# A change to a kernel

A Trainium2 kernel in raw Bass. Each change is traced through the code before it is run; then its result is given, and at the end why.

## The inputs

From the reference program:

~~~python
D_MODEL = 1024
BATCH = 1
SEQ = 512
DEPTH = 1
CHUNK = 64
POOL_WIDTH = 1024
POOL_WINDOWS = (2, 4, 8, 16)
POOL_GROUPS = len(POOL_WINDOWS)
POOL_GROUP_WIDTH = POOL_WIDTH // POOL_GROUPS
HGRN_WIDTH = 1024
HGRN_EXPAND = 128
HGRN_HEADS = HGRN_WIDTH // HGRN_EXPAND
HGRN_HEAD_V = HGRN_WIDTH // HGRN_HEADS
MIX_WIDTH = POOL_WIDTH + HGRN_WIDTH
IN_WIDTH = 2 * POOL_WIDTH + 4 * HGRN_WIDTH
EPS = 1e-6
GRID_W = 64
CTX_LEN = 256
D_MIX = D_MODEL
C_CONV = D_MIX // 2
CONV_K = 31
N_HEADS = 8
QK_NOPE = 64
QK_ROPE = 32
V_DIM = 64
Q_LORA = 384
KV_LORA = 256
D_FF = 2816
FFN_K = 3
Q_BLOCK = 128
ROPE_THETA = 10000.0
LN_EPS = 1e-5
ALPHA = (2 * DEPTH) ** 0.25
BETA = (8 * DEPTH) ** -0.25
D_IN = 2 * C_CONV + Q_LORA + KV_LORA + QK_ROPE
SOFTMAX_SCALE = (QK_NOPE + QK_ROPE) ** -0.5
_drawn_inputs = setup_inputs
def setup_inputs(seed=0):
    out = dict(first_inputs(seed))
    for name, value in second_inputs(seed + 1).items():
        if name != "x":
            out[name + "_2"] = value
    return out
def setup_inputs(seed=0):
    import zlib
    import numpy as np
    out = dict(_drawn_inputs(seed))
    spreads = {}
    factors = {'ada_b': 4.357,
     'pool_scale': 5.366,
     'hgrn_norm_w': 4.186,
     'norm_post_w': 3.524,
     'ctx_2': 7.958,
     'b_ada_2': 3.485,
     'conv_dw_b_2': 8.0,
     'conv_ln_g_2': 7.4,
     'conv_ln_b_2': 40.026,
     'q_norm_g_2': 8.0,
     'kv_norm_g_2': 8.0,
     'b_o_2': 5.389,
     'ln1_b_2': 2.683,
     'ffn_dw_b_2': 8.0,
     'b_down_2': 5.698,
     'ln2_b_2': 2.823}
    for name, (base, spread) in spreads.items():
        noise = np.random.default_rng([zlib.crc32(name.encode()), seed]).standard_normal(out[name].shape)
        drawn = base * np.exp(spread * noise) if base else spread * noise
        out[name] = __import__('jax').numpy.asarray(drawn.astype(out[name].dtype))
    for name, factor in factors.items():
        out[name] = (out[name] * factor).astype(out[name].dtype)
    return out
~~~

## The kernel

This version passes the check below. Parts that the changes do not touch are left out, as marked.

~~~python
import numpy as np
from contextlib import ExitStack
import concourse.bass as bass
from concourse import mybir
F32 = mybir.dt.float32
F32R = mybir.dt.float32r
U8 = mybir.dt.uint8
ALU = mybir.AluOpType
ACTF = mybir.ActivationFunctionType
AX = mybir.AxisListType
MUL, ADD, SUB = ALU.mult, ALU.add, ALU.subtract
S = 512
# ... lines 13 to 17 left out
NCTX = 256
NKEY = NCTX + S
# ... lines 20 to 102 left out
        self.handle, self.n, self.at = handle, 0, {}
# ... lines 104 to 106 left out
    def then_inc(self, sem, *names, by=1):
        sem.n += by
        for name in names:
            if self.ins is None:
                assert name not in sem.at, name
                sem.at[name] = sem.n
            assert sem.at[name] == sem.n, name
        if self.ins is not None:
            self.ins.then_inc(sem.handle, by)
        return self
class Eng:
    def __init__(self, e):
        self.e, self.seen = e, {}
    def wait_ge(self, sem, name=None):
        if self.e is None:
            return
        if isinstance(sem, tuple):
            if name is not None:
                having = [z for z in sem if name in z.at]
                assert having, name
                for z in having:
                    self.wait_ge(z, name)
            return
        value = sem.n if name is None else sem.at[name]
        if self.seen.get(id(sem), 0) < value:
            self.e.wait_ge(sem.handle, value)
            self.seen[id(sem)] = value
# ... lines 134 to 139 left out
    def mm(self, o, l, r, start, stop, skip=False):
        return self.put(lambda e: e.matmul(o, l, r, start=start, stop=stop, skip_group_check=skip))
    def mm3(self, o, lh, ll, rh, rl, first, last, skip=False):
        self.mm(o, lh, rh, first, False, skip)
        self.mm(o, lh, rl, False, False, skip)
        return self.mm(o, ll, rh, False, last, skip)
    def tr(self, o, i, idn):
        return self.put(lambda e: e.transpose(o, i, idn))
    def act(self, o, i, f, bias=0.0, scale=1.0, acc=None):
        if acc is not None:
            return self.put(lambda e: e.activation(o, i, f, bias=bias, scale=scale, accum_out=acc))
        if f == ACTF.Copy:
            return self.put(lambda e: e.activation(o, i, f))
        return self.put(lambda e: e.activation(o, i, f, bias=bias, scale=scale))
    def copy(self, o, i):
        return self.act(o, i, ACTF.Copy)
    def tt(self, o, a, b, op):
        return self.put(lambda e: e.tensor_tensor(o, a, b, op))
# ... lines 158 to 163 left out
    def dot(self, o, a, b, op, acc, scale=1.0, init=0.0):
# ... lines 165 to 168 left out
    def memset(self, o, v):
        return self.put(lambda e: e.memset(o, v))
# ... lines 171 to 184 left out
    def take(self, name, at=None):
# ... lines 186 to 191 left out
    def of(self, name):
        return self.bufs[self.no.get(name, 0)]
# ... lines 194 to 241 left out
class Sems:
    def __init__(self, nc, ctx):
# ... lines 244 to 253 left out
        self.p_sm = sem("p_sm")
        self.a_w, self.v_w = sem("a_w"), sem("v_w")
        self.a_ev, self.v_ev = sem("a_ev"), sem("v_ev")
        self.a_ax, self.v_ax = sem("a_ax"), sem("v_ax")
        self.a_h, self.v_h = sem("a_h"), sem("v_h")
        self.v_ada = sem("v_ada")
        self.a_s, self.v_s, self.g_s = sem("a_s"), sem("v_s"), sem("g_s")
# ... lines 261 to 265 left out
def vars_of(sems):
    out = []
    for z in (sems.par, sems.idn, sems.msk, sems.cs, sems.c, sems.x, sems.ctx, sems.crow, sems.out, sems.vec, sems.row, sems.raw, sems.early, sems.p_blk, sems.p_sm,
              sems.a_w, sems.v_w, sems.a_ev, sems.v_ev, sems.a_ax, sems.v_ax, sems.a_h, sems.v_h, sems.v_ada,
              sems.a_s, sems.v_s, sems.g_s, sems.v_st, sems.a_st, sems.g_acc, sems.g_cv, sems.v_cv, sems.a_cv, sems.added):
# ... lines 271 to 276 left out
def build_in(nc, ctx, A, out, consts, masks):
    def sb(name, shape, dt=F32, c=ctx):
        return c.enter_context(nc.sbuf_tensor(name, shape, dt))
    S_ = Sems(nc, ctx)
    EV, AX = (S_.a_ev, S_.v_ev), (S_.a_ax, S_.v_ax, S_.v_s, S_.v_h)
    IDN = sb("IDN", [128, 128])
# ... lines 283 to 298 left out
    main, aux = Banks(bank[0:4]), Banks(bank[4:8])
# ... lines 300 to 312 left out
    LB, LT, OML, BX = newcols(8), newcols(8), newcols(8), newcols(4)
    A1, G1, BG, BD, LC = newcols(8), newcols(8), newcols(8), newcols(8), newcols(32)
    SC1, SC2, SC1C, A2, B2 = newcols(8), newcols(8), newcols(8), newcols(8), newcols(8)
    CST, EPSC, NM = newcols(8), newcols(1), newcols(12)
# ... lines 317 to 333 left out
    HB = sb("HB", [128, 10, S], F32, c1)
    GP = sb("GP", [128, 2, S], F32, c1)
    AT = sb("AT", [128, S], F32, c1)
    KDT = sb("KDT", [128, S], F32, c1)
    E0 = sb("E0", [128, S], F32, c1)
    Q0 = sb("Q0", [128, S], F32, c1)
    QM = [Q0[:, :], E0[:, :]]
    SS = sb("SS", [128, 7, 128], F32, c1)
    XR = [PTA[:, 512 * i:512 * i + 512] for i in range(3)] + [sb("XR3", [128, S], F32, c1)[:, :]]
    UP = [UPA[:, i * (16 + S):(i + 1) * (16 + S)] for i in range(3)]
    XT = XL
    ROW = {"c": GP[:, :, :].rearrange("p a n -> p (a n)"), "cc": XT[:, 6:8, :].rearrange("p a n -> p (a n)"),
           "c2": CR2[:, :]}
# ... lines 347 to 359 left out
    c2 = ExitStack()
    FRONT = 7728
    XC = sb("XC", [128, 2, D], F32, c2)
    sb("XCP", [128, FRONT - 6144], F32, c2)
    HCH = sb("HCH", [128, 8, NCTX], F32R, c2)
    HCL = sb("HCL", [128, 8, NCTX], F32R, c2)
    c2.close()
# ... lines 367 to 373 stand in the diff
    sb("KP", [128, FRONT - 7680], F32, c2)
    CH = sb("CH", [128, 6, 512], F32R, c2)
    CL = sb("CL", [128, 6, 512], F32R, c2)
    VP = sb("VP", [128, 4, S + 30], F32, c2)
    CV = sb("CV", [128, 4, S], F32, c2)
    CS = sb("CS", [128, NKEY], F32, c2)
    lat = ExitStack()
    CQ = sb("CQ", [128, 3, S], F32, lat)
    CKV = sb("CKV", [128, 2, NKEY], F32, lat)
    KR = sb("KR", [128, NKEY], F32, lat)
    lat.close()
    VG = sb("VG", [128, 6, 768], F32, c2)
    CKH, CKL = (z[:, 3:6, :].rearrange("p a n -> p (a n)").rearrange("p (k n) -> p k n", n=NKEY) for z in (CH, CL))
    PR = [PTA[:, 512 * i:512 * i + 512] for i in range(3)]
    RCP = SCT[:, 48:56]
# ... lines 389 to 392 left out
    c2.close()
# ... lines 394 to 399 left out
    AH = sb("AH", [128, 22, S], F32R, c3)
    AL = sb("AL", [128, 22, S], F32R, c3)
    YG = [PTA[:, 512 * i:512 * i + 512] for i in range(3)] + [sb("YG3", [128, S], F32, c3)[:, :]]
    c3.close()
# ... lines 404 to 409 stand in the diff
    LM, LV, LR, LT2 = (LC[:, 16 + 4 * i:20 + 4 * i] for i in range(4))
    def raw_of(n):
        kind, i = place(n)[0]
        return EARLY[:, i, :] if kind == "early" else RAW[i]
# ... lines 414 to 416 left out
    def js(j):
        return slice(j * 128, (j + 1) * 128)
# ... lines 419 to 437 left out
    def y_bank(i, h):
        return main.of(("y", i, h)) if ("y", i, h) in main.no else aux.of(("y", i, h))
    def oy_bank(i, h):
        return main.of(("oy", i, h)) if h == 0 else aux.of(("oy", i, h))
    def tr_bank(q):
        return (main.of(q), S_.a_ev) if q in main.no else (aux.of(q), S_.a_ax)
    def halves_of(l, *tiles):
        return [z.rearrange("p (n b) -> p n b", b=1 << l) for z in tiles]
    def tap(i, b):
        return col("ffn_dw_w_2", 44 * i + b)
    CONV_AT = {"75a": 2, "75b": 4, "76": 3, "78": 3, "79": 3, "81": 2, "82": 2, "83": 6, "84": 6, "85": 6, "86": 2, "86b": 2}
# ... lines 449 to 456 stand in the diff
        if h == 7:
            return 29 + t if t < 2 else None
        return None if at is None else 8 + 3 * h + at
# ... lines 460 to 483 left out
        at = 48 if p == "end" or j == 3 else 2 if isinstance(p, str) else 6 * p[0] + p[1] + 2
# ... lines 485 to 489 left out
        at = [(h, tick_of(nb, t) - 16 * h) for h in range(8) if -8 <= tick_of(nb, t) - 16 * h < 23]
        return [(h, s if h else HEAD0.get(s, s)) for h, s in at if h or HEAD0.get(s, s) is not None]
    def sp_prog(e):
# ... lines 493 to 509 left out
        for n in range(len(LAY)):
            fetch(n)
            if n == to_x2:
                sp.wait_ge(S_.v_ax, ("dg", 7))
                sp.wait_ge(S_.v_h, ("mix", 3))
                for i in range(2):
                    sp.dma(XT2[:, 2 * i:2 * i + 2, :], xtok[:, 2 * i:2 * i + 2, :]).then_inc(S_.x[2 + i], "x2", by=16)
            if n == to_ctx:
                sp.wait_ge(S_.p_blk, B_OUT + 5)
                sp.wait_ge(S_.v_h, ("d", 0, 1))
# ... lines 520 to 526 left out
    def pool_prog(e):
        g = Eng(e)
        def power(o, i, n, name):
            g.tt(o, i, NPOW[:, 0:n], ALU.pow).then_inc(S_.g_s, name)
        def clear(h):
            g.wait_ge(*((S_.p_sm, ("kv", h - 1)) if h else (S_.v_h, ("h", 3))))
            g.memset(AT[:, :], 0.0).then_inc(S_.g_s, ("at0", h))
        def total(h, l):
# ... lines 535 to 539 left out
            else:
                g.wait_ge(S_.g_s, ("tot", h, l - 1))
            if l == 8 and h > 1:
                g.wait_ge(S_.v_s, ("ss", h - 2))
            g.tt(totals(h, l), f[:, :, 0:1].rearrange("p n b -> p (n b)"), f[:, :, 1:2].rearrange("p n b -> p (n b)"), MUL)\
                .then_inc(S_.g_s, ("tot", h, l))
# ... lines 546 to 559 left out
        g.memset(ONES[:, :], 1.0).then_inc(S_.g_s, "ones")
        g.memset(EPSC, EPS2)
        g.memset(NPOW[:, :], -0.5).then_inc(S_.g_s, "npow")
        g.wait_ge(S_.g_s, "npow")
        g.wait_ge(S_.v_s, "xv")
        power(sct(0)[:, 4:8], sct(0)[:, 8:12], 4, "xd")
        for u in UP:
            g.memset(u[:, 0:16], 0.0).then_inc(S_.g_s)
# ... lines 568 to 573 left out
        def pool_adds(p, m):
# ... lines 575 to 577 left out
            if was:
                g.wait_ge(S_.v_h, was)
            for i in range(p + 1):
                d, dst = 1 << i, UP[1 + i % 2]
                if i:
                    g.wait_ge(S_.g_s)
                op = g.tt(dst[:, 16:], src[:, 16:], src[:, 16 - d:528 - d], ADD)
                op.then_inc(S_.g_s, ("us", p, m) if i == p else ("us", p, m, i))
# ... lines 586 to 609 left out
        g.memset(VP[:, :, S + 15:S + 30], 0.0).then_inc(S_.g_s, "vp")
        g.wait_ge(S_.v_ax, "rk")
        power(RS[:, 8:14], RS[:, 0:6], 6, "prk")
        g.wait_ge(S_.v_ax, "rq")
# ... lines 614 to 626 stand in the diff
        for j in (2, 1):
            g.wait_ge(S_.v_cv, ("cv", 0))
            g.wait_ge(S_.v_cv, ("cv", j))
            g.tt(DG[:, :], DG[:, :] if j < 2 else CV[:, 0, :], CV[:, j, :], ADD).then_inc(S_.g_cv, ("n1", j))
# ... lines 631 to 640 left out
    def act_prog(e):
        a = Eng(e)
        def split(nb):
# ... lines 644 to 650 left out
            a.copy(WH[nb % NW][:, lo_:size], raw_of(n)[:, at + lo_:at + size]).then_inc(S_.a_w, nb)
# ... lines 652 to 654 left out
        def hgrn(h, step):
            Vb, Kb, Bb, Qb, Gb = head_bufs(h)
            if step == -6:
                a.wait_ge(S_.p_sm, ("vt", h))
                a.copy(Vb, aux.of(("vt", h))).then_inc(S_.a_ax, ("vt", h))
            if -3 <= step < 4:
# ... lines 661 to 666 left out
                a.copy(Xv[:, :, 0:half], Kv[:, :, 0:half]).then_inc(S_.a_s, ("xk", h, l))
                a.wait_ge(S_.v_s, ("uq", h, l))
                a.copy(Xv[:, :, half:blk], Qv[:, :, half:blk]).then_inc(S_.a_s, ("xq", h, l))
            elif step == 6:
# ... lines 671 to 673 left out
                a.copy(KDT[:, :], aux.of(("kt", h))).then_inc(S_.a_ax, ("kt", h))
# ... lines 675 to 679 left out
            elif step == 16:
                a.wait_ge(S_.g_s, ("pow", h))
                a.wait_ge(S_.v_h, ("h", 7))
                for j in range(4):
                    op = a.act(XT[:, h, js(j)], aux.of(("o", h))[:, js(j)], ACTF.Identity, scale=sct(h % 2)[:, 4 + j:5 + j])
                op.then_inc(S_.a_ax, ("o", h))
# ... lines 686 to 689 left out
        def gates(h):
            Vb, Kb, Bb, Qb, Gb = head_bufs(h)
            a.act(Kb, main.of(("z", h, 1)), ACTF.Sigmoid).then_inc(S_.a_ev, ("z", h, 1))
# ... lines 693 to 695 left out
            a.act(Kb, Kb, ACTF.Identity, bias=OML[:, h:h + 1], scale=LT[:, h:h + 1]).then_inc(S_.a_s, ("k", h))
        def head(h, b):
# ... lines 698 to 702 left out
            if b == 0:
                a.copy(Vb, z).then_inc(S_.a_ev, ("z", h, b))
            elif b == 1:
                gates(h)
            elif b == 2:
                a.copy(Qb, z).then_inc(S_.a_ev, ("z", h, b))
# ... lines 709 to 714 left out
        a.dma(IDN[:, :], consts[:, 0:128]).then_inc(S_.idn, "idn", by=16)
        a.wait_ge(S_.g_s, "npow")
        a.act(NM[:, 9:10], NPOW[:, 0:1], ACTF.Silu)
        def x_squares(i):
            a.wait_ge(S_.x[i // 2], "x")
            a.act(NORM2[i // 2], XLT[:, i, :], ACTF.Square, scale=2.0 ** -5, acc=sct(0)[:, i:i + 1]).then_inc(S_.a_s, ("xsq", i))
# ... lines 721 to 728 left out
        for i in range(4):
            a.wait_ge(S_.g_s, "xd")
            a.wait_ge(S_.v_s, ("xsq", 3))
            a.act(XLT[:, i, :], XLT[:, i, :], ACTF.Identity, scale=sct(0)[:, 4 + i:5 + i]).then_inc(S_.a_s, ("xs", i))
        def modulated(k):
            a.wait_ge(S_.p_sm, ("xh", k))
            a.wait_ge(S_.v_s, ("a1", k // 2))
            a.act(U[k], aux.of(("xh", k)), ACTF.Identity, bias=M1[:, k:k + 1], scale=A1[:, k:k + 1]).then_inc(S_.a_ax, ("xh", k))
        def h_high(k):
            a.wait_ge(S_.a_ax, ("xh", k))
            a.copy(HH[:, k, :], U[k]).then_inc(S_.a_h, ("h", k))
# ... lines 740 to 762 left out
        a.wait_ge(S_.v_h, ("h", 7))
        a.dma(ROW["cc"], A["rows"][:, D:2 * D]).then_inc(S_.crow, by=16)
        a.dma(ROW["c2"], A["rows"][:, 2 * D:3 * D]).then_inc(S_.crow, "cr", by=16)
# ... lines 766 to 770 left out
        a.copy(head_bufs(0)[4], main.of(("z", 0, 3))).then_inc(S_.a_ev, ("z", 0, 3))
# ... lines 772 to 776 left out
        for h in range(1, 8):
            for b in range(4):
                recur(4 * h + b)
                if h == 1 and b == 0:
# ... lines 781 to 786 left out
                    a.act(ROW["c2"], ROW["c2"], ACTF.Silu).then_inc(S_.a_s, "c2")
# ... lines 788 to 852 left out
        def y_squares(i, h):
# ... lines 854 to 856 left out
            a.act(XR[3], y_bank(i, h), ACTF.Square, scale=2.0 ** -5, acc=FY2[:, 4 * h + i:4 * h + i + 1])\
                .then_inc(S_.a_ev if ("y", i, h) in main.no else S_.a_ax, ("y", i, h))
            a.act(Q0[:, :], XLT[:, i, hs], ACTF.Square, scale=2.0 ** -5, acc=FE[:, 4 * h + i:4 * h + i + 1])\
                .then_inc(S_.a_st, ("gy2", i, h))
        def h_tile(stage, k, c, bias, scale):
# ... lines 862 to 864 left out
            if stage == "h2" and k == 0:
                a.wait_ge(S_.v_h, ("hc", 7))
            if (8 * c + k) >= 6:
                a.wait_ge(S_.v_h, (stage, (k - 6) % 8, c if k >= 6 else 0))
            bk, read = tr_bank(q)
            a.act(tscr(k, c), bk[:, 256 * (k % 2):256 * (k % 2) + 256], ACTF.Identity, bias=bias[:, k:k + 1],
                  scale=scale[:, k:k + 1]).then_inc(read, (stage, k, c), *[q] * (k % 2))
            a.wait_ge(read)
            a.copy(MH[:, k, cs], tscr(k, c)).then_inc(S_.a_h, (stage, k, c))
# ... lines 874 to 878 left out
        def vectors_out(name, n, rows, dst, done):
            a.wait_ge(S_.p_sm, name)
            a.copy(rows[0:8, 0:128 * n], aux.of(name)[0:8, 0:128 * n]).then_inc(S_.a_ax, name)
            a.wait_ge(S_.a_ax, name)
            a.dma(dst.rearrange("n (j p) -> j n p", p=128), rows[0:8, 0:128 * n].rearrange("j (n p) -> j n p", p=128))\
                .then_inc(S_.vec, done, by=16)
        for nb in range(B_OUT, B_OUT + 14):
# ... lines 886 to 900 left out
            elif nb in (B_OUT + 6, B_OUT + 7):
                i = nb - B_OUT - 6
                if i == 0:
                    a.wait_ge(S_.ctx, "ctx")
                    a.wait_ge(S_.v_h, ("mix", 1))
                    a.wait_ge(S_.v_s, ("ss", 7))
                a.wait_ge(S_.a_st)
                a.act(PTA[:, 0:D], XC[:, i, :], ACTF.Identity, scale=2.0 ** -10, acc=CST[:, i:i + 1]).then_inc(S_.a_st)
# ... lines 909 to 923 left out
        def ctx_tile(k):
# ... lines 925 to 929 left out
            if k > 5:
                a.wait_ge(S_.v_h, ("hc", k - 6))
            a.act(tscr(k, 0), (main if k < 6 else aux).of(name)[:, 256 * (k % 2):256 * (k % 2) + 256], ACTF.Identity,
                  bias=MC[:, k:k + 1], scale=SC1C[:, k:k + 1])\
                .then_inc(S_.a_ev if k < 6 else S_.a_ax, ("hctile", k), *[name] * (k % 2))
        def ctx_high(k):
            a.wait_ge(S_.a_ev if k < 6 else S_.a_ax, ("hctile", k))
            a.wait_ge(S_.p_blk, B_OUT + 13)
            a.copy(HCH[:, k, :], tscr(k, 0)).then_inc(S_.a_h, ("hc", k))
# ... lines 939 to 963 left out
        for k in range(8):
            h_tile("h2", k, 1, M2, SC1)
            if k == 3:
                a.wait_ge(S_.p_sm, "kvc")
                a.wait_ge(S_.v_s, ("x1", 3))
                a.copy(CKV[:, :, 0:NCTX], main.of("kvc")[:, :].rearrange("p (m n) -> p m n", m=2)).then_inc(S_.a_ev, "kvc")
        def glu(j, nb):
            a.wait_ge(S_.p_blk, nb + 1)
            a.wait_ge(S_.g_s, "vp")
            a.act(VP[:, j, 15:15 + S], main.of(("u2", j, 1)), ACTF.Sigmoid).then_inc(S_.a_ev, ("u2", j, 1))
        def tap_product(k):
            x, w = VP[:, ADDED, k:k + S], col("conv_dw_w_2", 4 * k + ADDED)
            if k == 0:
                a.wait_ge(S_.v_ev, ("u2", ADDED, 0))
                a.act(CV[:, ADDED, :], x, ACTF.Identity, bias=col("conv_dw_b_2", ADDED), scale=w).then_inc(S_.a_cv, ("prod", k))
# ... lines 979 to 984 left out
            a.act(product_of(k), x, ACTF.Identity, scale=w).then_inc(S_.a_cv, ("prod", k))
        a.dma(CS[:, :], consts[:, 704:704 + NKEY]).then_inc(S_.cs, "cs", by=16)
        split(76)
        a.wait_ge(S_.p_blk, 74)
        a.copy(CKV[:, 0, NCTX:NKEY], main.of(("kv", 0))).then_inc(S_.a_ev, ("kv", 0))
        a.wait_ge(S_.a_ev)
        a.wait_ge(S_.v_h, ("h2", 7, 1))
        a.act(PTA[:, 0:NKEY], CKV[:, 0, :], ACTF.Square).then_inc(S_.a_s, ("kvq", 0))
# ... lines 993 to 996 left out
        a.copy(CKV[:, 1, NCTX:NKEY], main.of(("kv", 1))).then_inc(S_.a_ev, ("kv", 1))
        a.wait_ge(S_.a_ev)
        a.act(PTA[:, NKEY:2 * NKEY], CKV[:, 1, :], ACTF.Square).then_inc(S_.a_s, ("kvq", 1))
        split(80)
        def latent(m):
            split(77 + m + NW)
            a.wait_ge(S_.p_blk, 77 + m)
            a.copy(CQ[:, m, :], main.of(("cq", m))).then_inc(S_.a_ev, ("cq", m))
# ... lines 1005 to 1010 left out
        latent(1)
        for i, (lo, hi) in enumerate(((0, 512), (512, NKEY))):
            for m in range(2):
# ... lines 1014 to 1021 stand in the diff
            a.copy(KH[i][64:128, :], KR[64:128, :]).then_inc(S_.a_h, ("kr", i))
        split(84)
        split(85)
        glu(1, 80)
        for m in range(3):
            a.wait_ge(S_.v_s, ("cqn", 0))
            a.copy(CH[:, m, :], CQ[:, m, :]).then_inc(S_.a_h, ("cq", m))
# ... lines 1029 to 1040 left out
        def key_high(h):
            for part, (lo, hi) in enumerate(((NCTX, NKEY), (0, NCTX))):
                a.wait_ge(S_.p_blk, KEY_BLOCK[h // 2])
                if h > 2:
                    a.wait_ge(S_.p_sm, ("s", h - 3, 5))
                z = main.of(("k", h // 2, part))
# ... lines 1047 to 1053 stand in the diff
        def value_tiles(g, q):
            if q < 2:
                a.wait_ge(S_.p_sm, ("v", g, q))
            else:
                a.wait_ge(S_.p_blk, VALUE_BLOCK[g])
            a.wait_ge(S_.v_h, ("cq", 2))
            a.wait_ge(S_.v_h, ("kr", 2))
            z = main.of(("v", g, q))
            for i in range(2):
                op = a.copy(VGs[:, 2 * q + i, 2 * g:2 * g + 2, 0:3:2, :],
                            z[:, 256 * i:256 * i + 256].rearrange("p (a s n) -> p a s n", a=2, s=2))
            op.then_inc(S_.a_ev, ("v", g, q))
# ... lines 1066 to 1074 stand in the diff
            if s > 4:
                a.wait_ge(S_.p_sm, ("o", (s - 5) // 6, (s - 5) % 6 // 3))
            else:
                a.wait_ge(S_.p_blk, 85)
            a.act(PR[s % 5], main.of(("s", h, t)), ACTF.Exp, scale=SCALE).then_inc(S_.a_ev, ("s", h, t))
        def values_out(h):
            o, z, p = OTS[h // 2 % 2], aux.of(("ov", h)), h // 2
# ... lines 1082 to 1084 left out
            for i in range(4):
                c = 65 * i + h % 2
                op = a.act(o[:, 128 * i + 64 * (h % 2):128 * i + 64 * (h % 2) + 64], z[:, c:c + 64], ACTF.Identity,
                           scale=RCP[:, 4 * (h % 2) + i:4 * (h % 2) + i + 1])
            op.then_inc(S_.a_ax, ("ov", h))
        def pair_high(p):
            a.wait_ge(S_.p_sm, ("ot", p))
            a.copy(MH[:, 4 + p, :], aux.of(("ot", p))).then_inc(S_.a_h, ("m", 4 + p))
# ... lines 1093 to 1097 left out
        a.act(ONESR, IDN[:, :], ACTF.Identity, bias=1.0, scale=0.0).then_inc(S_.a_s, "onesr")
# ... lines 1099 to 1103 left out
        a.act(NM[:, 8:9], NPOW[:, 0:1], ACTF.Exp).then_inc(S_.a_s)
# ... lines 1105 to 1110 left out
        split(93)
        query_high(1)
        for h in range(8):
            for t in range(6):
# ... lines 1115 to 1120 stand in the diff
                    maxima(h + 1, t - 1)
                if product_at(h, t):
                    tap_product(product_at(h, t))
                if t == 0 and h % 2 and h < 6:
# ... lines 1125 to 1156 left out
        a.act(VP[:, 2, 0:512], VP[:, 2, 0:512], ACTF.Ln, bias=EPSC).then_inc(S_.a_s)
        a.wait_ge(S_.a_s)
        a.act(VP[:, 2, 0:512], VP[:, 2, 0:512], ACTF.Exp, scale=-0.5).then_inc(S_.a_s, "crs")
        for j in range(4):
# ... lines 1161 to 1164 left out
            a.copy(MH[:, j, :], CV[:, j, :]).then_inc(S_.a_h, ("m", j))
# ... lines 1166 to 1190 left out
        for j in range(22):
            ys = [YG[(2 * j + m) % 4] for m in range(2)]
            for m in range(2):
# ... lines 1194 to 1197 left out
                if j < 2:
                    a.wait_ge(S_.v_h, ("h3", 7, 1))
                else:
                    a.wait_ge(*((S_.v_s, ("gv", j - 2)) if m else (S_.v_h, ("f", j - 2))))
                a.act(ys[m], main.of(("up", j, m)), ACTF.Identity, bias=col("ffn_dw_b_2", 22 * m + j),
                      scale=tap(1, 22 * m + j)).then_inc(S_.a_s, ("up", j, m))
            a.wait_ge(S_.v_ev, ("up", j, 0))
            a.act(ys[0], ys[0], ACTF.Silu).then_inc(S_.a_s, ("gs", j))
            a.wait_ge(S_.v_s, ("gv", j))
            a.copy(AH[:, j, :], ys[0]).then_inc(S_.a_h, ("f", j))
# ... lines 1208 to 1218 left out
        for c in range(2):
# ... lines 1220 to 1222 left out
            a.act(YG[3][:, 0:256], XLT[:, 3, cs], ACTF.Square, scale=2.0 ** -5, acc=LAST[:, 4 + c:5 + c]).then_inc(S_.a_st, ("f", "q3", c))
    def dve_prog(e):
        v = Eng(e)
        def split(nb):
# ... lines 1227 to 1231 left out
            v.tt(WL[i][:, lo_:size], raw_of(n)[:, at + lo_:at + size], WH[i][:, lo_:size].bitcast(F32), SUB).then_inc(S_.v_w, nb)
# ... lines 1233 to 1235 left out
        def dot(n, i, vec):
            _, name, j = LAY[n]
            w = raw_of(n)[:, D * i:D * i + D]
            dst, bias = (M1, "ada_b") if name == "ada_w" else (MC if vec == "cc" else M2, "b_ada_2")
            v.wait_ge(raw_sem(n), n)
            v.wait_ge(S_.a_s, "c" if vec == "c" else "c2")
# ... lines 1242 to 1254 left out
        def lo(dst, src, hi, ready, name):
            v.wait_ge(S_.a_h, ready)
            v.tt(dst, src, hi.bitcast(F32), SUB).then_inc(S_.v_h, name)
        def x_squares(i):
            v.wait_ge(S_.x[i // 2], "x")
            v.dot(NORM2[2], XLT[:, i, :], XLT[:, i, :], MUL, sct(0)[:, i:i + 1], scale=1.0 / D).then_inc(S_.v_s, ("xsq", i))
# ... lines 1261 to 1263 left out
        v.tt(LT, hlb, hlb, SUB).then_inc(S_.v_s, "lt")
# ... lines 1265 to 1291 left out
        v.tt(LB, LT, LT, SUB).then_inc(S_.v_s)
# ... lines 1293 to 1468 left out
        for nb in range(B_OUT, B_OUT + 14):
# ... lines 1470 to 1495 left out
            if nb in (B_OUT + 11, B_OUT + 12):
                for i in ((0, 1) if nb == B_OUT + 11 else (2, 3)):
                    v.wait_ge(S_.v_st)
                    v.dot(XSQ2, XT2[:, i, :], XT2[:, i, :], MUL, BX[:, i:i + 1], scale=1.0 / D).then_inc(S_.v_st, ("bx", i))
# ... lines 1500 to 1511 left out
        def before_second(c):
            cs = slice(2 * c, 2 * c + 2)
            vy, mg, me, md, mx, ry, mm, ex, sq, bx = (z[:, cs] for z in (VY, MG, ME, MD, MX, RY, MM, EX, SQ2, BX))
            v.wait_ge(S_.g_s, ("ry", c))
# ... lines 1516 to 1529 left out
            v.tt(ex, ex, sq, SUB).then_inc(S_.v_s, ("ex", c))
        def after_second(c):
            cs = slice(2 * c, 2 * c + 2)
            v.wait_ge(S_.g_s, ("rr", c))
# ... lines 1534 to 1571 left out
        def conv(place):
            for j, k in CONV[place]:
                if k == 0:
                    if j == 3:
                        v.wait_ge(S_.vec, "g2")
                    v.wait_ge(S_.v_ev, ("u2", j, 0))
# ... lines 1578 to 1582 left out
        def glu(j, nb):
            v.wait_ge(S_.a_ev, ("u2", j, 1))
            v.wait_ge(S_.p_blk, nb)
            v.tt(VP[:, j, 15:15 + S], VP[:, j, 15:15 + S], main.of(("u2", j, 0)), MUL).then_inc(S_.v_ev, ("u2", j, 0))
        def roped(part):
# ... lines 1588 to 1592 left out
            v.tt(KR[64:96, lo_:hi], z[64:96, 0:n], CS[64:96, lo_:hi], MUL).then_inc(S_.v_ev, ("kr", part))
            v.wait_ge(S_.v_ev, ("kr", part))
            v.tt(KR[64:96, lo_:hi], KR[64:96, lo_:hi], TMPQ[64:96, 0:n], ADD).then_inc(S_.v_s, ("kr", part))
            v.wait_ge(S_.v_s, ("kr", part))
# ... lines 1597 to 1605 left out
        v.tt(PTA[:, 0:NKEY], PTA[:, 0:NKEY], PTA[:, NKEY:2 * NKEY], ADD).then_inc(S_.v_s, "kva")
# ... lines 1607 to 1609 left out
        v.ts(RS[:, 0:6], aux.of("rk")[:, 0:6], 1.0 / 256, EPS2, MUL, ADD).then_inc(S_.v_ax, "rk")
        roped(0)
        v.wait_ge(S_.g_s, "prk")
# ... lines 1613 to 1634 left out
        for i in range(3):
            v.wait_ge(S_.a_h, ("kr", i))
            v.tt(KL[i][64:128, :], KR[64:128, :], KH[i][64:128, :].bitcast(F32), SUB).then_inc(S_.v_h, ("kr", i))
            if i == 0:
                v.wait_ge(S_.p_sm, "rq")
                v.ts(sct(0)[:, 0:4], aux.of("rq")[:, 0:4], 1.0 / 384, EPS2, MUL, ADD).then_inc(S_.v_ax, "rq")
        v.wait_ge(S_.g_s, "prq")
# ... lines 1642 to 1646 left out
        for m in range(3):
            op = v.stt(CQ[:, m, :], CQ[:, m, :], col("q_norm_g_2", m), aux.of("rqd"), MUL, MUL)
# ... lines 1649 to 1652 left out
        for m in range(3):
            lo(CL[:, m, :], CQ[:, m, :], CH[:, m, :], ("cq", m), ("cq", m))
# ... lines 1655 to 1659 left out
        split(88)
        conv("85")
        split(89)
        glu(3, 84)
# ... lines 1664 to 1674 stand in the diff
                z = main.of(("k", h // 2, part))[64 * (h % 2):64 * (h % 2) + 64, 0:hi - lo_]
                v.tt(KL[h % 3][0:64, lo_:hi], z, KH[h % 3][0:64, lo_:hi].bitcast(F32), SUB)\
                    .then_inc(S_.v_ev, *[("k", h // 2, part)] * (h % 2), *[("kl", h)] * part)
        def maxima(h, j):
            c = 4 * (h % 2) + j
            v.wait_ge(S_.p_sm, ("mx", h, j))
            if h > 1:
                v.wait_ge(S_.a_s, ("dgr", h - 2, j))
            v.maxneg(NM[:, c:c + 1], PB[2 + (j % 2 if h == 0 else 0)][:, 0:NKEY]).then_inc(S_.v_ax, ("mx", h, j), ("mx2", h, j))
        def divisors(h):
            c = 64 * (1 - h % 2)
            z = aux.of(("ov", h))[:, 0:260].rearrange("p (i n) -> p i n", n=65)[:, :, c:c + 1].rearrange("p i n -> p (i n)")
            v.wait_ge(S_.p_sm, ("o", h, 1))
            if h > 1:
                v.wait_ge(S_.a_ax, ("ov", h - 2))
            v.recip(RCP[:, 4 * (h % 2):4 * (h % 2) + 4], z).then_inc(S_.v_s, ("rcp", h))
        def pair_low(p):
            v.wait_ge(S_.a_h, ("m", 4 + p))
# ... lines 1693 to 1699 stand in the diff
        maxima(0, 0)
        maxima(0, 1)
        maxima(0, 2)
        split(92)
# ... lines 1704 to 1710 stand in the diff
                if t == 0 and h % 2 and h < 6:
                    key_low(h + 1)
                if t == 0 and h:
                    divisors(h - 1)
# ... lines 1715 to 1718 left out
                if t == 3 and h < 6:
                    query(h + 2)
                if t == 4 and h < 7:
                    maxima(h + 1, 3)
# ... lines 1723 to 1730 stand in the diff
                    split(QUERY_BLOCK[h + 2] + NW)
                if t == 5 and h == 2:
                    split(VALUE_BLOCK[1] + NW)
# ... lines 1734 to 1742 left out
        v.ts(cm, aux.of("cvs"), 1.0 / 512, None, MUL).then_inc(S_.v_ax, "cvs")
# ... lines 1744 to 1747 left out
        v.stt(cv_, aux.of("cvq"), 1.0 / 512, cv_, MUL, SUB).then_inc(S_.v_ax, "cvq")
        for j in range(4):
            v.tt(CV[:, j, :], CV[:, j, :], cm, SUB).then_inc(S_.v_cv, ("cc", j))
        v.wait_ge(S_.a_s, "crs")
        for j in range(4):
            v.wait_ge(S_.v_cv, ("cc", j))
            v.tt(CV[:, j, :], CV[:, j, :], cv_, MUL).then_inc(S_.v_cv, ("cn", j))
            if j:
                lo(ML[:, j - 1, :], CV[:, j - 1, :], MH[:, j - 1, :], ("m", j - 1), ("m", j - 1))
        v.wait_ge(S_.v_cv)
        v.wait_ge(S_.a_h, ("m", 3))
        v.tt(ML[:, 3, :], CV[:, 3, :], MH[:, 3, :].bitcast(F32), SUB).then_inc(S_.v_h, ("m", 3))
        def residual(stage, i, h, z, gate, x):
            hs = slice(512 * h, 512 * h + 512)
            done = S_.v_ax if h == (stage == "o") else S_.v_ev
# ... lines 1763 to 1767 left out
        def ln_cols(stage, lo_, hi):
# ... lines 1769 to 1779 left out
            v.tt(var, var, q, SUB).then_inc(S_.v_s, (stage, "v", lo_))
        def ln_apply(lo_, hi):
            cs = slice(lo_, hi)
            v.wait_ge(S_.g_s, ("o", "pow", lo_))
# ... lines 1784 to 1822 left out
        for j in range(22):
            ys = [YG[(2 * j + m) % 4] for m in range(2)]
            for m in range(2):
# ... lines 1826 to 1830 left out
                v.stt(y[:, 1:S], z[:, 0:S - 1], tap(0, 22 * m + j), y[:, 1:S], MUL, ADD).then_inc(S_.v_s, ("dw", j, m))
                v.wait_ge(S_.v_s, ("dw", j, m))
                v.stt(y[:, 0:S - 1], z[:, 1:S], tap(2, 22 * m + j), y[:, 0:S - 1], MUL, ADD)\
                    .then_inc(S_.v_ev, ("up", j, m))
            v.wait_ge(S_.a_s, ("gs", j))
            v.wait_ge(S_.v_ev, ("up", j, 1))
# ... lines 1837 to 1841 left out
        def last_half(c):
# ... lines 1843 to 1846 left out
            v.tt(x, z, gate[:, cs], MUL).then_inc(S_.v_ev)
            v.wait_ge(S_.v_ev)
# ... lines 1849 to 1865 left out
        def f_first(i):
            for c in range(2):
# ... lines 1868 to 1870 left out
                v.stt(XLT[:, i, cs], XLT[:, i, cs], LM[:, i:i + 1], row_of["ln2_g_2"][:, cs], SUB, MUL)                    .then_inc(S_.v_s, ("fg", i, c))
        def f_second(i):
            for c in range(2):
                cs = slice(512 * c, 512 * c + 512)
                v.wait_ge(S_.g_s, ("f", "pow", i))
# ... lines 1876 to 1878 left out
        for nb in range(B_DOWN, len(BLOCKS) - NW):
# ... lines 1880 to 1886 left out
            if nb == B_DOWN + 10:
                v.wait_ge(S_.v_h, ("f", 21))
# ... lines 1889 to 1902 left out
    def pe_prog(e):
        pe = Eng(e)
        def take(name, at=None):
# ... lines 1906 to 1909 left out
        def take_aux(name, at=None):
            bk = aux.take(name, at)
            if aux.before(name) is not None:
                pe.wait_ge(AX, aux.before(name))
            return bk
        def sums(bk, src, n, c, first=None, last=True, skip=False):
# ... lines 1916 to 1919 left out
        def spread(name, src, n, ready, bk=None):
# ... lines 1921 to 1923 left out
        def tiles(bk, nb, xh, xl, ks, nk, tick=None, first=True, last=True, ready=None, sem=None, w=128, part=None,
                  order=None):
# ... lines 1926 to 2007 left out
        def hgrn(h, step):
# ... lines 2009 to 2047 left out
            elif step == 9:
# ... lines 2049 to 2051 left out
                pe.wait_ge(S_.a_ax, ("vt", h))
                pe.wait_ge(S_.v_ax, ("in", h, 6))
                pe.wait_ge(S_.v_ev, ("s7", h))
# ... lines 2055 to 2057 left out
                pe.wait_ge(S_.a_ax, ("kt", h))
# ... lines 2059 to 2067 left out
            elif step == 18:
                bk = take_aux(("dg", h), 0)
                pe.wait_ge(S_.a_ax, ("o", h))
# ... lines 2071 to 2129 left out
        at = aux.no[("y", 3, 0)]
# ... lines 2131 to 2162 left out
        def halves(first, names, stage, turn):
            bks = [take(name) for name in names]
            for c in range(2):
                cs = slice(256 * c, 256 * c + 256)
                for k in range(8):
                    pe.wait_ge(S_.v_h, (stage, k, c))
# ... lines 2169 to 2181 left out
        ybk = [aux.no[("y", i, 1)] for i in (1, 2, 3)]
        turn_tiles("h2", 0, XLT, "x1", {0: ybk[0], 1: at, 2: ybk[1]})
        bk = take("kvc")
        for m in range(2):
            if m:
                turn_tiles("h2", 0, XLT, "x1", {3: ybk[0]})
            tiles(bk[:, NCTX * m:NCTX * m + NCTX], 74 + m, hch, hcl, (), 8, ready=lambda k: ("hc", k), part="kvc" if m else False)
# ... lines 2189 to 2191 left out
        tiles(take(("kr", 0)), 76, hh, hl, (), 8, part=False)
        tiles(take(("kr", 1))[:, 0:NCTX], 76, hch, hcl, (), 8)
        take_aux("g2t")
        pe.wait_ge(S_.v_ada, ("w_ada_2", 47, "c2"))
        pe.wait_ge(S_.v_s, "bd")
        turned("g2t", M2[:, 16:24], BG, M2[:, 40:48], BD)
        def tick(k):
            if k == 1:
                bk = take_aux("rk")
# ... lines 2201 to 2208 left out
        def tick(k):
            if k == 4:
                bk = take_aux("rq")
                pe.wait_ge(S_.v_s, ("qa", 2))
                sums(bk, TMP, 4, 0).then_inc(S_.p_sm, "rq")
        tiles(take(("u2", 1, 0)), 80, hh, hl, range(8), 8, tick)
        tiles(take(("u2", 1, 1)), 81, hh, hl, range(8), 8, lambda k: spread("rqd", DG, 4, "rqd") if k == 3 else None)
        for nb in range(82, 86):
            tiles(take(("u2", (nb - 78) // 2, nb % 2)), nb, hh, hl, (), 8)
# ... lines 2218 to 2225 stand in the diff
        def value_tiles(g, q, at=None):
            nb = VALUE_BLOCK[g]
            wh, wl = WH[nb % NW], WL[nb % NW]
            bk = take(("v", g, q), at)
            pe.wait_ge(S_.v_w, nb)
            for t in (2 * q, 2 * q + 1):
                for k in range(2):
                    cs = slice(256 * k, 256 * k + 256)
                    op = pe.mm3(bk[:, 256 * (t % 2):256 * (t % 2) + 256], CKH[:, k, js(t)], CKL[:, k, js(t)], wh[:, cs], wl[:, cs],
# ... lines 2235 to 2239 left out
        def maxima(h, j):
            b = 2 * (j % 2) if h == 0 else 0
            z = [take_aux(("mx", h, j), b), take_aux(("mx2", h, j), b + 1)]
            pe.wait_ge(S_.a_h, ("q", h))
            pe.wait_ge(S_.a_h, ("k", h))
            pe.wait_ge(S_.a_h, ("kr", 2))
            pe.mm(z[0], QH[h % 3][:, js(j)], KH[h % 3][:, 0:512], True, True)
# ... lines 2247 to 2259 stand in the diff
            else:
                bk = aux.of(("ov", h))
            pe.wait_ge(S_.g_s, "vone")
            pe.wait_ge(S_.a_ev, ("v", h // 4, 2))
            c = 192 * (h // 2) + 127 * (h % 2)
            for t in range(3 * part, 3 * part + 3):
                pe.wait_ge(S_.a_ev, ("s", h, t))
                p = PR[(6 * h + t) % 5]
                for i in range(4):
                    for n in range(2):
                        q = 128 * i + 64 * n
                        op = pe.mm(bk[64 * n:64 * n + 64, 65 * i:65 * i + 65], p[:, q:q + 64], VG[:, t, c:c + 65],
                                   t == 0 and i == 0, t == 5 and i == 3, True)
            op.then_inc(S_.p_sm, ("o", h, part))
        def turned_pair(p):
            bk = take_aux(("ot", p), 3 if p < 3 else 2)
            pe.wait_ge(S_.a_ax, ("ov", 2 * p + 1))
            for i in range(4):
                op = pe.tr(bk[:, js(i)], OTS[p % 2][:, js(i)], IDN[:, :])
# ... lines 2279 to 2314 left out
        def conv_sums():
# ... lines 2316 to 2321 left out
            pe.mm(bk, ONES[:, :], CV[:, 3, :], False, True).then_inc(S_.p_sm, "cvs")
            pe.mm(bk2, ONES[:, :], VP[:, 3, 0:512], False, True).then_inc(S_.p_sm, "cvq")
# ... lines 2324 to 2431 left out
    for it in stream_layout():
# ... lines 2433 to 2438 left out
        for name, at, r0, nk, sets in blocks:
# ... lines 2440 to 2472 left out
~~~

## The check

Each version is built for the chip and then run in the instruction-level simulator with its race detector on. The run must end, and the outputs must be finite and agree with the reference within bounds. A version can fail by a data race, a semaphore race, a deadlock, NaN or inf, wrong values, a read of memory that it has not written, or a refusal by the build. The simulator fills memory that was never written with NaN and refuses most reads of bytes that still belong to an earlier tile.

## Change 1, to the kernel above

~~~diff
--- before.py
+++ after.py
@@ -367,7 +367,8 @@
     c2 = ExitStack()
     TMPQ = sb("TMPQ", [128, S], F32, c2)
     OT = sb("OT", [128, S], F32, c2)
-    DGR = [sb(f"DGR{i}", [128, S], F32R, c2) for i in range(2)]
+    DGR = sb("DGR", [128, S], F32R, c2)
+    QS = sb("QS", [128, S], F32, c2)
     TMP = sb("TMP", [128, 1024], F32, c2)
     KH = [sb(f"KH{i}", [128, NKEY], F32R, c2) for i in range(3)]
     KL = [sb(f"KL{i}", [128, NKEY], F32R, c2) for i in range(3)]
@@ -404,6 +405,10 @@
     MH, ML = HH, HL
     QH, QL = [MH[:, i, :] for i in range(3)], [ML[:, i, :] for i in range(3)]
     ONESR = MH[:, 3, 0:128]
+    def late(h):
+        return h not in (1, 3, 5)
+    def query_low_of(h):
+        return (S_.g_s if h else S_.v_h), ("q", h)
     FY2, FGY, FE, FXG = (FS[:, 8 * i:8 * i + 8] for i in range(4))
     MX, VY, MG, ME, MD, RY, MM, EX, SQ2, RR, R2, R3 = (FS[:, 32 + 4 * i:36 + 4 * i] for i in range(12))
     LS, LQ = LC[:, 0:8], LC[:, 8:16]
@@ -449,8 +454,8 @@
     GLU_AT = {1: "82", 2: "84", 3: "86"}
     def conv_step(h, t):
         if h > 5:
-            return ((0, 1, 2, 2, 1, 2), (2, 1, 2, 2, 1, 2))[h - 6][t]
-        return ((0, 1, 1, 1, 0, 3), (0, 0, 1, 1, 0, 2))[h % 2][t]
+            return ((0, 1, 1, 2, 1, 1), (1, 1, 1, 1, 1, 1))[h - 6][t]
+        return ((0, 1, 1, 1, 0, 3), (0, 0, 1, 1, 0, 4))[h % 2][t]
     ADDED = 1
     def product_at(h, t):
         at = {0: 0, 2: 1, 3: 2}.get(t)
@@ -614,13 +619,32 @@
         power(sct(0)[:, 4:8], sct(0)[:, 0:4], 4, "prq")
         g.wait_ge(S_.v_h, ("cq", 2))
         g.wait_ge(S_.v_h, ("kr", 2))
+        g.memset(TMPQ[96:128, :], 0.0).then_inc(S_.g_s, "qzero")
         g.memset(VGs[:, :, :, 1, :], 1.0).then_inc(S_.g_s, "vone")
-        for k in range(2, 31):
+        def add_tap(k):
             g.wait_ge(S_.a_cv, ("prod", k))
             if k > 3:
                 g.wait_ge(S_.added[k % 2], ("tap", k - 2))
             lane, x = LANES[k % 2], product_of(k)
             g.put(lambda e: e.dma_start(lane, x, accum_op=ADD)).then_inc(S_.added[k % 2], ("tap", k), by=16)
+        def query_turned(h):
+            g.wait_ge(S_.v_ev, ("q", h))
+            g.tt(TMPQ[64:96, :], TMPQ[64:96, :], QS[64:96, :], ADD).then_inc(S_.g_s, ("qr", h))
+        def query_low(h):
+            g.wait_ge(S_.a_h, ("q", h))
+            g.tt(QL[h % 3], TMPQ[:, :], QH[h % 3].bitcast(F32), SUB).then_inc(S_.g_s, ("q", h))
+        for k in range(2, 8):
+            add_tap(k)
+        query_turned(1)
+        query_low(1)
+        for h in range(8):
+            for t in range(6):
+                if t == 3 and h < 6:
+                    query_turned(h + 2)
+                if product_at(h, t):
+                    add_tap(product_at(h, t))
+                if t == 3 and h < 6:
+                    query_low(h + 2)
         g.wait_ge(S_.p_sm, ("s", 7, 0))
         for k in (29, 30):
             g.wait_ge(S_.added[k % 2], ("tap", k))
@@ -1014,8 +1038,8 @@
                 a.wait_ge(S_.v_s, ("ckn", i))
                 a.copy(CKH[:, m, lo:hi], CKV[:, m, lo:hi]).then_inc(S_.a_h, ("ck", i, m))
         latent(2)
+        a.act(KR[96:128, :], CS[96:128, :], ACTF.Identity, bias=IDN[96:128, 96:97], scale=0.0).then_inc(S_.a_s, "krr")
         a.wait_ge(S_.v_s, ("kr", 1))
-        a.copy(KR[96:128, :], KR[64:96, :]).then_inc(S_.a_s, "krr")
         a.wait_ge(S_.a_s)
         for i in range(3):
             a.wait_ge(S_.p_blk, 76)
@@ -1047,7 +1071,8 @@
                 op = a.copy(KH[h % 3][0:64, lo:hi], z[64 * (h % 2):64 * (h % 2) + 64, 0:hi - lo])
             op.then_inc(S_.a_h, ("k", h))
         def query_high(h):
-            a.wait_ge(S_.v_ev, ("q", h))
+            a.wait_ge(*((S_.g_s, ("qr", h)) if h else (S_.v_s, ("qr", 0))))
+            a.wait_ge(S_.g_s, "qzero")
             if h > 2:
                 a.wait_ge(S_.p_sm, ("s", h - 3, 5))
             a.copy(QH[h % 3], TMPQ[:, :]).then_inc(S_.a_h, ("q", h))
@@ -1066,9 +1091,12 @@
         def maxima(h, j):
             c = 4 * (h % 2) + j
             a.wait_ge(S_.v_ax, ("mx", h, j))
-            if h > 1:
-                a.wait_ge(S_.p_sm, ("s", h - 2, 5))
-            a.act(DGR[h % 2][:, js(j)], IDN[:, :], ACTF.Identity, scale=NM[:, c:c + 1]).then_inc(S_.a_s, ("dgr", h, j))
+            if h:
+                a.wait_ge(S_.p_sm, ("mr", h - 1))
+            a.act(DGR[:, js(j)], IDN[:, :], ACTF.Identity, scale=NM[:, c:c + 1]).then_inc(S_.a_s, ("dgr", h, j))
+        def query_row(h):
+            a.wait_ge(S_.p_sm, ("mr", h))
+            a.copy(QH[h % 3][96:128, :], aux.of(("mr", h))[96:128, :]).then_inc(S_.a_ax, ("mr", h))
         def power_of(h, t):
             s = 6 * h + t
             a.wait_ge(S_.p_sm, ("s", h, t))
@@ -1115,6 +1143,10 @@
                 if t in (3, 4) and h < 7:
                     maxima(h + 1, t - 1)
                 power_of(h, t)
+                if t == 0 and late(h):
+                    query_row(h)
+                if t == 5 and h < 7 and not late(h + 1):
+                    query_row(h + 1)
                 if t == 2 and h % 2 and h < 6:
                     split(KEY_BLOCK[(h + 1) // 2] + NW)
                 if t in (1, 2) and h < 7:
@@ -1664,11 +1696,14 @@
         conv("86")
         def query(h):
             v.wait_ge(S_.p_blk, QUERY_BLOCK[h])
+            z = main.of(("q", h))
             if h:
-                v.wait_ge(S_.v_h, ("q", h - 1))
-            v.tt(TMPQ[:, :], main.of(("q", h)), CS[:, NCTX:NKEY], MUL).then_inc(S_.v_ev, ("q", h))
-        def query_low(h):
-            lo(QL[h % 3], TMPQ[:, :], QH[h % 3], ("q", h), ("q", h))
+                v.wait_ge(*query_low_of(h - 1))
+            v.tt(QS[64:96, :], z[96:128, :], CS[96:128, NCTX:NKEY], MUL)
+            v.tt(TMPQ[0:96, :], z[0:96, :], CS[0:96, NCTX:NKEY], MUL).then_inc(S_.v_ev, ("q", h))
+            if h == 0:
+                v.wait_ge(S_.v_ev, ("q", 0))
+                v.tt(TMPQ[64:96, :], TMPQ[64:96, :], QS[64:96, :], ADD).then_inc(S_.v_s, ("qr", 0))
         def key_low(h):
             v.wait_ge(S_.a_h, ("k", h))
             for part, (lo_, hi) in enumerate(((NCTX, NKEY), (0, NCTX))):
@@ -1693,7 +1728,7 @@
             v.tt(ML[:, 4 + p, :], aux.of(("ot", p)), MH[:, 4 + p, :].bitcast(F32), SUB).then_inc(S_.v_h, ("m", 4 + p), ("ot", p))
         query(0)
         split(90)
-        query_low(0)
+        lo(QL[0], TMPQ[:, :], QH[0], ("q", 0), ("q", 0))
         split(91)
         key_low(0)
         key_low(1)
@@ -1704,7 +1739,6 @@
         maxima(0, 3)
         query(1)
         split(93)
-        query_low(1)
         conv("86b")
         for h in range(8):
             for t in range(6):
@@ -1723,8 +1757,6 @@
                 conv((h, t))
                 if t == 2 and h % 2 and h < 6:
                     split(KEY_BLOCK[(h + 1) // 2] + NW)
-                if t == 5 and h < 6:
-                    query_low(h + 2)
                 if t == 5 and h in (2, 4, 6):
                     pair_low(h // 2 - 1)
                 if t == 5 and h < 6:
@@ -2218,8 +2250,15 @@
         def query(h, at=None):
             tiles(take(("q", h), at), QUERY_BLOCK[h], lambda k: CH[:, k, :], lambda k: CL[:, k, :], (), 3,
                   ready=lambda k: ("cq", k))
+        def query_row(h):
+            bk = take_aux(("mr", h), 0)
+            pe.wait_ge(S_.a_s, "onesr")
+            pe.wait_ge(S_.a_s, ("dgr", h, 3))
+            pe.mm(bk, ONESR, DGR[:, :], True, True).then_inc(S_.p_sm, ("mr", h))
         def keys(p, at=(None, None)):
             for part, (lo_, hi) in enumerate(((NCTX, NKEY), (0, NCTX))):
+                if p and part:
+                    query_row(2 * p - 1)
                 pe.wait_ge(S_.v_h, ("ck", 1, 1))
                 tiles(take(("k", p, part), at[part])[:, 0:hi - lo_], KEY_BLOCK[p], lambda k: CKH[:, k, lo_:hi],
                       lambda k: CKL[:, k, lo_:hi], (), 2, part=None if part else False)
@@ -2247,13 +2286,20 @@
             pe.mm(z[1][:, 0:256], QH[h % 3][:, js(j)], KH[h % 3][:, 512:NKEY], True, True).then_inc(S_.p_sm, ("mx", h, j))
         def scores(h, t):
             bk = take(("s", h, t), t % 2)
-            pe.wait_ge(S_.v_h, ("q", h))
+            direct = t == 0 and late(h)
+            pe.wait_ge(*query_low_of(h))
             pe.wait_ge(S_.v_ev, ("kl", h))
             pe.wait_ge(S_.v_h, ("kr", 2))
-            pe.mm3(bk, KH[h % 3][:, js(t)], KL[h % 3][:, js(t)], QH[h % 3], QL[h % 3], True, False)
-            pe.wait_ge(S_.a_s, "onesr")
-            pe.wait_ge(S_.a_s, ("dgr", h, 3))
-            pe.mm(bk, ONESR, DGR[h % 2][:, :], False, True).then_inc(S_.p_sm, ("s", h, t))
+            if not direct:
+                pe.wait_ge(S_.a_ax, ("mr", h))
+            op = pe.mm3(bk, KH[h % 3][:, js(t)], KL[h % 3][:, js(t)], QH[h % 3], QL[h % 3], True, not direct)
+            if direct:
+                pe.wait_ge(S_.a_s, "onesr")
+                pe.wait_ge(S_.a_s, ("dgr", h, 3))
+                op = pe.mm(bk, ONESR, DGR[:, :], False, True)
+            op.then_inc(S_.p_sm, ("s", h, t))
+            if direct:
+                query_row(h)
         def values(h, part):
             if part == 0:
                 bk = take_aux(("ov", h), 2 + h % 2)
~~~

### Trace

1. Hunks in order.
- H1: `DGR` becomes one F32R tile; new F32 tile `QS`, same byte total.
- H2: helpers `late(h)` (false for 1, 3, 5) and `query_low_of(h)` (`v_h` for h=0, else `g_s`).
- H3: `conv_step` counts.
- H4 (Pool): memset `TMPQ[96:128]` "qzero"; tap DMAs interleaved with `query_turned` (`TMPQ`, `QS`, `g_s` "qr") and `query_low` (`QL`, `g_s` "q").
- H5 (ACT): `KR[96:128]` written from `CS`, `IDN`.
- H6 (ACT): `query_high` waits "qr", "qzero".
- H7 (ACT): `maxima` writes the single `DGR`, waits `p_sm` ("mr", h-1); new `query_row` copies aux bank "mr" into `QH[96:128]`.
- H8 (ACT): calls of `query_row`.
- H9 to H12 (DVE): `query` writes `QS[64:96]`, `TMPQ[0:96]`; `query_low` leaves DVE for h>0.
- H13, H14 (PE): `query_row` into aux bank 0; `scores` adds the maximum directly only at t=0 of late heads.

2. H1, H3. Old counts: 6+4 per pair over three pairs is 30, plus 10+10, total 50. New: 6+6 per pair is 36, plus 6+6, total 48? Row h=6 is 0+1+1+2+1+1 = 6, row h=7 is 6; so 48 against 50. Recount of the old h=6 row: 0+1+2+2+1+2 = 8, not 10; old total 30+8+10 = 48. The counts agree.

3. H9, operands. `v.tt(QS[64:96, :], z[96:128, :], CS[96:128, ...], MUL)` has one PSUM and one SBUF input, both starting at partition 96, output at 64. The Trainium skill (VectorE: DVE Perf Modes) says the back end compares start partitions of SBUF inputs only; there is one here. The add for h=0 and the Pool add read `TMPQ[64:96]` and `QS[64:96]`, same start, all SBUF. `query_low` on Pool is all SBUF, but writes the F32R tile `QL`; the Trainium skill does not say whether GpSimd may write float32r. That stays open as a build risk.

4. H9, who covers the `QS` write? It carries no `then_inc`; the next DVE op increments ("q", h) on `v_ev`. Pool waits `v_ev` ("q", h) before reading `QS`, and DVE itself waits ("q", 0) before its add. The cover rests on the later op of the same FIFO queue. Overwrite of `QS` and `TMPQ` by `query(h)`: it waits `query_low_of(h-1)`. For h=2 that is `g_s` ("q", 1), after Pool waited `a_h` ("q", 1), after ACT waited ("qr", 1). Reads by `query_turned(1)`, `query_high(1)` and `query_low(1)` are all finished.

5. H4, memset of `TMPQ[96:128]`. Prior users of `TMPQ` in `roped` precede `v_h` ("kr", 2), which Pool waits on. ACT reads after "qzero". DVE's `lo(QL[0], TMPQ[:, :], ...)` waits `a_h` ("q", 0), which follows "qzero". Pool `query_low` reads after `a_h` ("q", h). In `query_turned` then `query_low`, Pool to Pool passes through ACT's "qr" wait. Closed.

6. H4, the write of `QL`. DVE's old `query_low` wrote `QL[h%3]`; Pool now does after `a_h` ("q", h), and ACT waits ("s", h-3, 5) first for h>2. PE's read of `QL[h%3]` for head h-3 is complete by then.

7. H5. The instruction now precedes the wait ("kr", 1). It writes `KR[96:128]`; DVE's `roped` writes `KR[64:96]` only, disjoint partitions. It reads `CS`, loaded by `a.dma(CS...)` on `S_.cs`. Is ACT ordered after that DMA? No ACT wait on `cs` is printed. ACT waits `v_s` ("ckn", i) just above; on DVE `roped(0)` reads `CS` before the "prk" wait and the "ckn" ops, so DVE has waited for "cs" (in omitted lines 1588 to 1592 or earlier) before "ckn". The order is transitive. `KR` aliases earlier tiles in `c1`; the old copy wrote the same bytes only one DVE wait later, and ("kr", 0) already wrote the `KR` columns of part 0. Exact aliasing is not printed. Value: scale 0, bias `IDN[96:128, 96]`, so row 96 is ones and rows 97 to 127 zero.

8. Arithmetic. Q rows 64:96 become z[64:96]·CS[64:96] + z[96:128]·CS[96:128], the sum that the duplicated `KR` rows formed before. Row 96 of `QH` is zero during PE `maxima`, so maxima are unshifted. Bank "mr" = ONESᵀ·DGR holds −max per query on every row; copied into `QH[96:128]`, it meets K row 96 = 1 in hi·hi, K rows 97+ = 0, and `KL` rows 96+ = 0. `QL` row 96 = 0 − 0. For late heads t=0 gets the shift via `ONESR`; t≥1 via row 96. Both round the same −max to F32R; all tiles share one shift up to that rounding, and `DGR` is already F32R, so the copy reproduces it.

9. H7, `QH[96:128]` write against readers. Readers: PE `maxima(h, j)`, PE `scores(h, 0)`, Pool `query_low(h)` or, for h=0, DVE's `lo(QL[0], ...)` (all 128 partitions).
- Late h: PE issues "mr" after `scores(h, 0)`, which waited `query_low_of(h)`. Matmuls complete in program order per the Trainium skill (TensorE: Matmul & The Clock Gate), so "mr" covers all three.
- h = 1, 3, 5: PE `query_row(h)` sits inside `keys((h+1)/2)`, waiting "onesr" and ("dgr", h, 3). `maxima` reads are covered through "dgr" ← "mx". Is Pool `query_low(h)` covered? PE has not yet run `scores(h, ·)`. A chain via DVE: `query(h+1)` waits ("q", h) on `g_s`. DVE runs `query(h+1)` at trip (h-1, t=3), then `maxima(h, 3)` at (h-1, t=4). For h=1: `query(2)` at (0,3) waits ("q",1); `maxima(1,3)` increments `v_ax`; ACT waits it, increments ("dgr",1,3); PE waits it, increments ("mr",1); ACT `query_row(1)` waits that. Same for 3 at (2,3) and 5 at (4,3), since h-1<6. The race is closed by that chain.

10. Single `DGR`. ACT `maxima(h)` waits ("mr", h-1), the last PE read of `DGR` for h-1, after the direct matmul. Aux bank 0: `take_aux` waits the previous name in `AX`; "mr" is released by `a_ax` ("mr", h), "mx" by `v_ax`. Both are in the tuple.

11. Deadlock. Late h=2: PE `scores(2,0)`, `query_row(2)`; ACT `power_of(2,0)`, `query_row(2)`, then `maxima(3,0)` at t=1 needs ("mr",2), already given. h=1: ACT at (0,5) needs ("mr",1); PE gives it in `keys(1)` after ("dgr",1,3) from ACT at (0,4). ACT's `maxima(2,0)` at (1,1) needs ("mr",1). PE must place `keys(1)` after `scores(0,3)` and `maxima(1,3)` and before `scores(1,0)`, and after `scores(0,5)` or before it; either order resolves. If it stood before `scores(0,3)`, ACT would stall at `power_of(0,3)`. The PE loop is omitted. DVE's `key_low(2)` at (1,0) and the split at t=2 fit a placement at the end of head 0. Pool: `product_at(0,·)` gives 8, 9, 10, following taps 2 to 7; h=7 gives 29, 30. ACT's place for `query_high(h+2)` is omitted.

12. Forecast. No printed line gives a certain fault. The riskiest new access is ACT's write of `QH[h % 3][96:128]` for h = 1, 3, 5 against Pool's `query_low`, closed by `v.wait_ge(*query_low_of(h - 1))` ahead of DVE `maxima(h, 3)`. Open risks are Pool's F32R write, the unseen PE loop, and the unflagged `QS` write. A pass is expected.

Verdict before the run: it passes the check (chance of passing: 62 in 100).

### Result

The version failed with a data race.

~~~text
RaceCondition: Serialization hazard (Pool instruction with Q7 core 0 writing SBUF partitions 96-111 then Pool instruction with Q7 core 6 writing SBUF partitions 96-111): the earlier instruction is Pool instruction #114 and engine Pool is only synchronized with Pool instructions through #113 when the current instruction issues; two Q7 cores both reading, or both writing, the same 16 SBUF partitions at the same time can corrupt data and hang the Pool engine (seen on trn2 hardware). Make the Pool engine wait for the earlier instruction's completion before it issues the current one.
Earlier instruction:
I-540 :  PL Memset wait:S[v_h]>=66 out=[dt.float32@TMPQ_set+49152:[[512, 32], [1, 512]]] mode=Const constant=0  update:S[g_s]++1
Current instruction:
I-541 :  PL Memset out=[dt.float32@VG_set+64:[[4608, 128], [192, 24], [1, 64]]] mode=Const constant=1065353216  update:S[g_s]++1
~~~

## Trying a fix

The earlier instruction, I-540 (Pool #114), is `g.memset(TMPQ[96:128, :], 0.0)`, which change 1 adds. The current one, I-541, is the `VGs` memset "vone" over 128 partitions. Cores count from the operand's start partition, so core 0 serves partitions 96-111 in I-540 and core 6, 6·16 = 96, serves them in I-541. I-541 has no wait, and Pool is synchronized only through #113. Step 5 checked `TMPQ`'s users but not this pair.

The repair has to make Pool wait for "qzero" before "vone". The same slip follows at `query_turned(1)`: it starts at partition 64, so cores 0 and 1 serve partitions 64-95, which cores 4 and 5 serve in "vone". Its wait on ("q", 1) passes through no printed wait on "vone". A wait on "vone" closes that pair. Later pairs are already chained through `query_high` and `query_low_of`.

~~~diff
--- before.py
+++ after.py
@@ -621,5 +621,7 @@
         g.wait_ge(S_.v_h, ("kr", 2))
         g.memset(TMPQ[96:128, :], 0.0).then_inc(S_.g_s, "qzero")
+        g.wait_ge(S_.g_s, "qzero")
         g.memset(VGs[:, :, :, 1, :], 1.0).then_inc(S_.g_s, "vone")
+        g.wait_ge(S_.g_s, "vone")
         def add_tap(k):
             g.wait_ge(S_.a_cv, ("prod", k))
~~~

Both waits name increments that Pool has already issued, so neither can deadlock, and they take no space and change no count. With them, each change of Pool start partition follows a completed instruction: `query_low(1)` follows ("qr", 1) through ACT, and `query_turned(2)` follows ("q", 1) through DVE. The run stopped early in the attention part, so the unseen placement of `keys` and of `query_high` and the new `QH` row remain untested. A pass is more likely than not. Chance of passing: 72 in 100.

The patched version passed the check.

The pass confirms that the wait on "qzero" ends the reported hazard; the patched version was not run on a chip. The wait on "vone" had no run of its own, so its need is argued from the core mapping only. It is needed before `query_turned(1)` but stands earlier, so it also orders the tap DMAs for k = 2 to 7 after the "vone" memset, which the rule does not ask for. The change stays whole.

## Why change 1 failed

The rule is that two Q7 cores must not both read, or both write, the same 16 SBUF partitions at once, even where two writes go to different tensors and share no byte. The message states it and reports corruption and hangs seen on trn2. The Trainium skill (GPSIMD Engine Reference) states that consecutive Pool instructions are no barrier between the cores.

Before the change, the `VGs` memset followed the two `v_h` waits directly, with no memset on part of the partitions ahead of it.

The trace in hindsight. Step 5 ended "Closed." after it had examined Pool-to-Pool order only among users of `TMPQ`, as if Pool instructions on different tensors needed no order. Step 12's "No printed line gives a certain fault" is false, and so is its choice of the `QH` write as the riskiest access. Step 3 treated the Pool add on `TMPQ[64:96]` for legality only, not for the unwaited Pool instruction ahead of it.

Step 2's first total of 50 was corrected on the spot; 30+8+10 = 48 and 36+6+6 = 48 hold. The code behind two open risks of step 12, Pool's F32R write of `QL` and the `QS` write without an increment, is unchanged in the patched version, as is the chain of step 9. The build accepted Pool's write, and the race detector reported none of the three. No run on a chip tested the order that the `QS` write rests on.

To carry over. When a change adds a GpSimd compute instruction, compare its start partition with that of each Pool compute instruction before or after it that may still be running beside it, even on other tensors and with DMAs issued in between. Where the two give the same 16 partitions to different cores and both read or both write there, look for a wait, direct or through other engines, on the earlier one's completion.
